# Two transformer layers with gated attention branches, feed-forward and final norm

A Trainium2 kernel in raw Bass, and a series of changes to it. Each change is traced through the code, then its result is given.

Each engine runs its own program, a loop over `LAYERS`, and the programs are ordered only by counted semaphores. The sync engine loads 132 weight chunks per layer into a four-slot ring `w_raw`; the scalar engine copies each into `w_top`, the vector engine puts the remainder into `w_rem`, and the tensor engine forms three products per weight block from these and the split activations, such as `h_hi` and `h_lo`. A layer goes through 18 projection tiles, the 12 steps of `MIX` for compressed attention and gates, five attention turns of 16 tiles, the branch merge, the output projection and the feed-forward part. The eight PSUM banks are shared by all of these, and `w_used`, `lin_evac` and similar counts tell when a bank has been filled or read. After the layers a last sum of squares over `x` gives the final norm.

## The inputs

The reference program's inputs, by name, type and shape:

~~~text
x: float32 [1, 512, 1024]
attn_norm: float32 [2, 1024]
w_in: float32 [2, 1024, 5400]
b_in: float32 [2, 5400]
pool_w: float32 [2, 4, 64, 64]
pool_scale: float32 [2, 256]
cmp_pos: float32 [2, 2, 32, 64]
cmp_w1: float32 [2, 2, 2048, 256]
cmp_b1: float32 [2, 2, 256]
cmp_w2: float32 [2, 2, 256, 64]
cmp_b2: float32 [2, 2, 64]
w_br_pool: float32 [2, 256, 1024]
w_br_nsa: float32 [2, 512, 1024]
w_br_moba: float32 [2, 256, 1024]
w_out: float32 [2, 1024, 1024]
ffn_norm: float32 [2, 1024]
w_gate: float32 [2, 1024, 2816]
w_up: float32 [2, 1024, 2816]
w_down: float32 [2, 2816, 1024]
final_norm: float32 [1024]
~~~

## The kernel

This version passes the check below. Parts that the changes do not touch are left out, as marked.

~~~python
from contextlib import ExitStack
import concourse.bass as bass
from concourse import mybir
ALU = mybir.AluOpType
ACT = mybir.ActivationFunctionType
AX = mybir.AxisListType
F32 = mybir.dt.float32
F32R = mybir.dt.float32r
BF16 = mybir.dt.bfloat16
ds = bass.ds
P = 128
D = 1024
S = 512
LAYERS = 2
DK = D // P
QT = S // P
HD = 64
FF = 2816
FT = FF // P
EPS = 1e-6
NEG = -1e30
QSCALE = HD ** -0.5
CMP_STRIDE = 16
NCMP = (S - 32) // CMP_STRIDE + 1
NC_PAD = 32
GELU_A = 0.044715
GELU_B = 0.7978845608028654
CH = 1024
RING = 4
C_F1, C_MIX, C_AT, C_BR, C_OUT, C_GU, C_DN, NCH = 0, 18, 30, 50, 58, 66, 110, 132
MIX = "GkkGkkGvvvvG"
MIX_G = MIX.count("G")
GATE_AHEAD = 2
K_END, V_END = MIX.rindex("k"), MIX.rindex("v")
NLIN = 43
F1 = [(768, "kc", 0), (896, "vc", 0), (1024, "k", 0), (1280, "k", 1), (1816, "k", 2), (1944, "k", 3),
      (256, "q", 0), (384, "q", 1), (512, "q", 2), (640, "q", 3), (1560, "q", 4), (1688, "q", 5),
      (1152, "v", 0), (1408, "v", 1), (2072, "v", 2), (2200, "v", 3), (0, "u", 0), (128, "u", 1)]
ROPED = [c for c, t in enumerate(F1) if t[1] in ("kc", "k", "q")]
VTILES = [c for c, t in enumerate(F1) if t[1] == "v"]
NG_COL, NG, GT_W = 1536, 24, 32
BG_COL = 2328
V_AN, V_B1N, V_BNG, V_BG, V_PS, V_FN, V_CB2, V_POS, V_CB2V, NV = 0, 8, 26, 27, 51, 53, 61, 62, 94, 158
W_NG, W_2K, W_2V, W_PW, NSW = 0, 192, 448, 576, 832
K_ID, K_ONE, K_COS, K_SIN, K_CM0, K_CM1, K_INV, K_INVW, NK = 0, 128, 256, 768, 1280, 1408, 1536, 1568, 1570
POOL_SQ = 6
DVE_LINKS, POOL_LINKS = 58, 30
def trunk(nc, xT, weights, vectors, small, hidden_bias, consts, causal, final_norm, out):
    KB = 1024
    base = 16640
    at = {}
    def place(name, shape, dt, offset):
        at[name] = offset
        return nc.alloc_sbuf_tensor_at(name, shape, dt, offset=base + offset)
# ... lines 55 to 135 left out
    with ExitStack() as ctx:
        def sem(name):
            return ctx.enter_context(nc.semaphore(name))
        bank = [ctx.enter_context(nc.psum_tensor(f"bank{b}", [P, S], F32)) for b in range(8)]
# ... lines 140 to 233 left out
        class Chain:
            def __init__(self, eng, s, l, per_layer):
                self.eng, self.s, self.base, self.k, self.per = eng, s, l * per_layer, 0, per_layer
            def link(self, ins):
                ins.then_inc(self.s, 1)
                self.k += 1
                self.eng.wait_ge(self.s, self.base + self.k)
            def enter(self, i, n, step, first=0):
                self.outer = (self.base, self.k, n, step, first)
                self.base = self.base + i * step
                self.k -= first * step
            def leave(self):
                base, k, n, step, first = self.outer
                assert self.k - k == step - first * step, (self.s, self.k - k)
                self.base, self.k = base, k + n * step
            def end(self):
                assert self.k == self.per, (self.s, self.k)
        def flat_rows(dram, i):
            return dram[ds(i, 1)].rearrange("a p n -> p (a n)")
        def settle(eng):
            eng.sem_inc(passed, 1)
        def flat(ap):
            return ap.rearrange("p a s -> p (a s)")
        block = ctx.enter_context(nc.Block())
        @block.sync
        def _(sp):
            sp.dma_start(x[:, 0:2, :], xT[:, 0:2, :]).then_inc(x_first, 16)
            with sp.Fori(0, LAYERS) as l:
                sp.wait_ge(h_ready, 16 * l + 1)
                sp.dma_start(vec[:], flat_rows(vectors, l)).then_inc(small_in, 16)
                def loads(first, n):
                    with sp.Fori(0, n // RING) as i:
                        for j in range(RING):
                            slot = (first + j) % RING
                            sp.wait_ge(w_used, NCH * l + RING * i + (first + j + 1))
                            sp.dma_start(w_raw[:, slot, :], flat_rows(weights, NCH * l + RING * i + (first + j))
                                         ).then_inc(raw_in[slot], 16)
                def stack_tokens(kv):
                    if kv == 0:
                        sp.wait_ge(roped, 11 * l + 1)
                    else:
                        sp.wait_ge(y_done, NLIN * l + 2)
                        sp.wait_ge(cb_ready, 2 * l + 1)
                    for g in range(2):
                        src = cmp_src[HD * g:HD * g + HD, kv, :]
                        sp.dma_start(cmp_x[0:HD, g, :], src).then_inc(cx_in, 16)
                        sp.dma_start(cmp_x[HD:P, g, 0:S - 1], src[:, 1:S]).then_inc(cx_in, 16)
                def load_one(c, i=None):
                    at_c = NCH * l + c if i is None else NCH * l + RING * i + c
                    sp.wait_ge(w_used, at_c + 1)
                    sp.dma_start(w_raw[:, c % RING, :], flat_rows(weights, at_c)).then_inc(raw_in[c % RING], 16)
                def stage(s, q_src, kv_tile, heads):
                    sp.dma_start(st_q[:, s, :], q_src).then_inc(staged[s], 16)
                    for half, g in enumerate(heads):
                        sp.dma_start(st_k[HD * half:HD * half + HD, s, :],
                                     ks[HD * g:HD * g + HD, kv_tile, :]).then_inc(staged[s], 16)
                        sp.dma_start(st_v[:, s, :, HD * half:HD * half + HD],
                                     vs[:, :, kv_tile, HD * g:HD * g + HD]).then_inc(staged[s], 16)
                def turn(i, q_srcs, kv_tiles, heads):
                    for j in range(RING):
                        load_one(C_AT + RING + j, i)
                        if j % 2:
                            s = j // 2
                            sp.wait_ge(at_pv, 80 * l + 16 * i + (8 * s + 8 + 2))
                            stage(s, q_srcs[s], kv_tiles[s], heads)
# ... lines 299 to 326 left out
        def _(pe):
# ... lines 328 to 332 left out
            pe.wait_ge(const_in, 48)
            def split_product(dst, top, rem, hi, lo, first, last, skip=False):
                nc.tensor.matmul(dst, top, hi, start=first, stop=False, skip_group_check=skip)
                nc.tensor.matmul(dst, rem, hi, start=False, stop=False, skip_group_check=skip)
                return nc.tensor.matmul(dst, top, lo, start=False, stop=last, skip_group_check=skip)
            def column_tile(slot, dst, hi, lo, k0=0, k1=DK, each=None):
                for k in range(k0, k1):
                    if each is not None:
                        each(k)
                    mm = split_product(dst, w_top[:, slot, k * P:k * P + P], w_rem[:, slot, k * P:k * P + P],
                                       hi[:, k, :], lo[:, k, :], k == k0, k == k1 - 1)
                return mm
            def sum_squares(norm):
                pe.wait_ge(ssq_ready, POOL_SQ * norm + POOL_SQ)
                nc.tensor.matmul(bank[7][:], ones, ssq[:], start=True, stop=False)
                pe.wait_ge(sq_sum, norm + 1)
                nc.tensor.matmul(bank[7][:], ones, sq_a[:, 0, :], start=False, stop=True).then_inc(ms_done, 1)
            with pe.Fori(0, LAYERS) as l:
                def turn_v(n):
                    pe.wait_ge(y_done, NLIN * l + VTILES[n] + 1)
                    if n >= 2:
                        pe.wait_ge(v_ready, 4 * l + n - 1)
                    for t in range(QT):
                        mm = nc.tensor.transpose(bank[4 + n % 2][:, t * P:t * P + P],
                                                 vt[:, n % 2, t * P:t * P + P], ident)
                    mm.then_inc(vt_done, 1)
                for c in range(18):
                    pe.wait_ge(w_ready, NCH * l + c + 1)
                    if c >= 4:
                        pe.wait_ge(lin_evac, NLIN * l + c - 3)
                    each = (lambda k: pe.wait_ge(h_ready, 16 * l + k + 2)) if c == 0 else None
                    column_tile(c % RING, bank[c % 4][:], h_hi, h_lo, each=each).then_inc(w_used, 1)
                    if c == 2:
                        sum_squares(2 * l)
                    if c - 2 in VTILES:
                        turn_v(VTILES.index(c - 2))
                pe.wait_ge(ng_split, l + 1)
                pe.wait_ge(lin_evac, NLIN * l + 15)
                for k in range(DK):
                    mm = split_product(bank[2][0:NG, :], ng_hi[:, k * NG:k * NG + NG], ng_lo[:, k * NG:k * NG + NG],
                                       h_hi[:, k, :], h_lo[:, k, :], k == 0, k == DK - 1)
                mm.then_inc(ng_done, 1)
                def hidden_chunk(c, kv, q):
                    pe.wait_ge(w_ready, NCH * l + c + 1)
                    for jj in range(4):
                        top, rem = (w[:, c % RING, jj * 256:jj * 256 + 256] for w in (w_top, w_rem))
# ... lines 379 to 382 left out
                        mm = nc.tensor.matmul(dst, lo, top, start=False, stop=q == 3 and jj == 3)
                    mm.then_inc(w_used, 1)
                def turn_hidden(kv):
                    pe.wait_ge(gelu_done, 2 * l + kv + 1)
                    for m in range(2):
                        mm = nc.tensor.matmul(bank[7 - kv][:, 256 + m * 2 * NCMP:256 + (m + 1) * 2 * NCMP],
                                              hid[0:2 * NCMP, 1, m * P:m * P + P], ident[0:2 * NCMP, 0:2 * NCMP],
                                              start=True, stop=True)
                    mm.then_inc(ht_done, 1)
                gate_n, hidden_n = 0, 0
                for m, kind in enumerate(MIX):
                    c = C_MIX + m
                    if kind == "G":
                        pe.wait_ge(w_ready, NCH * l + c + 1)
                        pe.wait_ge(lin_evac, NLIN * l + 19 + gate_n - 3)
                        column_tile(c % RING, bank[(19 + gate_n) % 4][:], h_hi, h_lo).then_inc(w_used, 1)
                        gate_n += 1
                    else:
# ... lines 401 to 406 left out
                    if m == 2:
                        pe.wait_ge(d_ready, 2 * l + 2)
                        pe.wait_ge(v_ready, 4 * l + 4)
                        for t in range(2):
                            nc.tensor.matmul(bank[4 + t][:], sw[:, W_PW + t * P:W_PW + t * P + P], pool_d[:, t, :],
                                             start=True, stop=True).then_inc(py_done, 1)
                        pe.wait_ge(y_done, NLIN * l + 19)
                        settle(pe)
                        for t in range(QT):
                            mm = nc.tensor.transpose(bank[6][:, t * NG:t * NG + NG], ng_sig[0:NG, t * P:t * P + P],
                                                     ident[0:NG, 0:NG])
                        mm.then_inc(ngt_done, 1)
                    if m == K_END + 1:
                        turn_hidden(0)
                        pe.wait_ge(ht_ready, 2 * l + 1)
                        pe.wait_ge(a_ready, 2 * l + 2)
                        for half in range(2):
                            mm = nc.tensor.matmul(bank[4][:, 0:2 * NCMP], sw[:, W_2K + half * P:W_2K + half * P + P],
                                                  hidT[:, 0, half * 2 * NCMP:(half + 1) * 2 * NCMP],
                                                  start=half == 0, stop=half == 1)
                        mm.then_inc(kc_done, 1)
                    if m == K_END + 2:
                        pe.wait_ge(kc_ready, l + 1)
                        pe.wait_ge(roped, 11 * l + 11)
                        for qt in range(QT):
                            for h in range(8):
                                half = HD * (h % 2)
                                col = (qt * 4 + h // 2) * NC_PAD
                                mm = nc.tensor.matmul(bank[5 - h % 2][:, col:col + NC_PAD],
                                                      qs[half:half + HD, h // 2, qt * P:qt * P + P],
                                                      kcmp[half:half + HD, h // 4, :], start=True, stop=True)
                        mm.then_inc(cs_done, 1)
                def gate_steps(i, t):
                    j, k0 = t // 4, 2 * (t % 4)
                    c = C_AT + j
                    if k0 == 0:
                        pe.wait_ge(w_ready, NCH * l + RING * i + (c + 1))
                        pe.wait_ge(lin_evac, NLIN * l + RING * i + (19 + MIX_G + j - 1))
                    for k in (k0, k0 + 1):
                        mm = split_product(bank[7 - j % 2][:], w_top[:, c % RING, k * P:k * P + P],
                                           w_rem[:, c % RING, k * P:k * P + P], h_hi[:, k, :], h_lo[:, k, :],
                                           k == 0, k == DK - 1)
                    if k0 == DK - 2:
                        mm.then_inc(w_used, 1)
                for t in range(GATE_AHEAD):
                    gate_steps(0, t)
                turn_hidden(1)
                pe.wait_ge(ht_ready, 2 * l + 2)
                for g in range(2):
                    for a in range(4):
                        for m in range(2):
                            mm = nc.tensor.matmul(bank[6][32 * a:32 * a + NCMP, g * HD:g * HD + HD],
                                                  hidT[:, 1, (m * 2 + g) * NCMP:(m * 2 + g + 1) * NCMP],
                                                  sw[:, W_2V + m * HD:W_2V + m * HD + HD], start=m == 0, stop=m == 1)
                mm.then_inc(vc_done, 1)
                pe.wait_ge(cp_ready, l + 1)
                for quad in range(2):
                    for qt in range(QT):
# ... lines 465 to 469 left out
                pe.wait_ge(cpt_ready, 2 * l + 2)
                pe.wait_ge(lin_evac, NLIN * l + 19 + MIX_G)
                for pair in range(4):
                    half = HD * (pair % 2)
# ... lines 474 to 476 left out
                def scores(i, t):
                    s, half, qt = t // 8, HD * (t // 4 % 2), t % 4
                    if t % 8 == 0:
                        pe.wait_ge(staged[s], 400 * l + 80 * i + 80)
                    pe.wait_ge(at_exp, 80 * l + 16 * i + (t + 1))
                    n = (qt + 1) * P
                    nc.tensor.matmul(bank[t % 2][:, 0:n], st_q[half:half + HD, s, qt * P:qt * P + P],
                                     st_k[half:half + HD, s, 0:n], start=True, stop=False)
                    nc.tensor.matmul(bank[t % 2][:, qt * P:n], k16[:, 0, :], k16[:, 1, :],
                                     start=False, stop=True).then_inc(at_s, 1)
                def turn_probs(i, t):
                    pe.wait_ge(at_exp, 80 * l + 16 * i + (t + 1 + 2))
                    pe.wait_ge(at_ca if t % 2 else at_cd, 40 * l + 8 * i + (t // 2 + 1))
                    for kt in range(t % 4 + 1):
                        mm = nc.tensor.transpose(bank[2 + t % 2][:, kt * P:kt * P + P],
                                                 probs[:, t % 2, kt * P:kt * P + P], ident)
                    mm.then_inc(at_t, 1)
                def tile_out(i, t, first=False, last=False):
                    h, qt = t // 4, t % 4
                    pe.wait_ge(at_ca if t % 2 else at_cd, 40 * l + 8 * i + (t // 2 + 2))
# ... lines 497 to 503 left out
                        mm = nc.tensor.matmul(bank[4 + h % 2][:, qt * HD:qt * HD + HD], pT[:, t % 2, kt, :],
                                              st_v[:, h // 2, kt, HD * (h % 2):HD * (h % 2) + HD],
                                              start=kt == 0, stop=kt == qt)
                    mm.then_inc(at_pv, 1)
                def pair_out(i, dst, branches):
                    pe.wait_ge(at_scale, 20 * l + 4 * i + (2 * branches[-1] + 2 + 2))
                    pe.wait_ge(at_o, 6 * l + i + 1)
                    for qt in range(QT):
                        for s in branches:
                            mm = nc.tensor.matmul(dst[:, qt * P:qt * P + P], o_row[:, s, qt, :], ident,
                                                  start=s == branches[0], stop=s == branches[-1])
                    mm.then_inc(ot_done, 1)
                def attention_turn(i, first, last):
                    for t in range(16):
                        if t + 1 < 16:
                            scores(i, t + 1)
                        elif not last:
                            scores(i + 1, 0)
                        if t == 0 and first:
                            pe.wait_ge(co_ready, l + 1)
                        turn_probs(i, t)
                        if t >= 1:
                            tile_out(i, t - 1, first, last)
                        elif not first:
                            tile_out(i - 1, 15)
                        if t == 2 and not first:
                            pair_out(i - 1, bank[5], (0, 1))
                        if t == 10 and last:
                            pair_out(i, bank[5], (0,))
                        if t >= GATE_AHEAD or not first:
                            gate_steps(i, t)
                scores(0, 0)
                attention_turn(0, True, False)
                with pe.Fori(1, 4) as i:
                    attention_turn(i, False, False)
                attention_turn(4, False, True)
                tile_out(4, 15)
                pair_out(4, bank[0], (1,))
                for n in range(DK):
                    pe.wait_ge(w_ready, NCH * l + C_BR + n + 1)
                    if n >= 2:
                        pe.wait_ge(br_mul, 8 * l + n - 1)
                    each = (lambda k: pe.wait_ge(abc_ready, 8 * l + k + 1)) if n == 0 else None
                    slot, b = (C_BR + n) % RING, 3 * (n % 2)
                    column_tile(slot, bank[b][:], abc_hi, abc_lo, 0, 2, each)
                    column_tile(slot, bank[b + 1][:], abc_hi, abc_lo, 2, 6, each)
                    column_tile(slot, bank[b + 2][:], abc_hi, abc_lo, 6, 8, each).then_inc(w_used, 1)
                def out_products(n, k0, k1):
                    slot = (C_OUT + n) % RING
                    for k in range(k0, k1):
# ... lines 554 to 558 left out
                    if k1 == DK:
                        mm.then_inc(w_used, 1)
                for n in range(2):
                    pe.wait_ge(w_ready, NCH * l + C_OUT + n + 1)
                    out_products(n, 0, DK - 1)
                for n in range(2):
                    out_products(n, DK - 1, DK)
                for n in range(2, DK):
                    pe.wait_ge(w_ready, NCH * l + C_OUT + n + 1)
                    pe.wait_ge(x_ready, 16 * l + 8 + n - 1)
                    out_products(n, 0, DK)
                def gate_up(i, j, each=None):
                    pe.wait_ge(w_ready, NCH * l + 4 * i + (C_GU + j + 1))
                    pe.wait_ge(gu_evac, 44 * l + 4 * i + (j + 1))
                    column_tile((C_GU + j) % RING, bank[j][:], h_hi, h_lo, each=each).then_inc(w_used, 1)
                for j in range(4):
                    gate_up(0, j, (lambda k: pe.wait_ge(h_ready, 16 * l + 8 + k + 2)) if j == 0 else None)
# ... lines 576 to 580 left out
                pe.wait_ge(gu_evac, 44 * l + 48)
                def down(slot, hi, lo, first, last):
                    for n in range(DK):
                        mm = split_product(bank[n][:], w_top[:, slot, n * P:n * P + P],
                                           w_rem[:, slot, n * P:n * P + P], hi, lo, first, last)
                        if last and n < DK - 1:
                            mm.then_inc(dn_done, 1)
                    mm.then_inc(w_used, 1)
                def down_static(f):
                    pe.wait_ge(w_ready, NCH * l + C_DN + f + 1)
                    pe.wait_ge(f_ready, FT * l + f + 1)
                    down((C_DN + f) % RING, act_hi[:, f, :], act_lo[:, f, :], f == 0, f == FT - 1)
                down_static(0)
                down_static(1)
                with pe.Fori(0, 4) as i:
                    for j in range(4):
                        pe.wait_ge(w_ready, NCH * l + 4 * i + (C_DN + 2 + j + 1))
                        pe.wait_ge(f_ready, FT * l + 4 * i + (2 + j + 1))
                        down((C_DN + 2 + j) % RING, flat(act_hi[:, ds(4 * i + (2 + j), 1), :]),
                             flat(act_lo[:, ds(4 * i + (2 + j), 1), :]), False, False)
                for f in range(18, FT):
                    down_static(f)
            for k in range(DK):
                pe.wait_ge(sq_act, 4 * LAYERS + k + 1)
                ins = nc.tensor.matmul(bank[0][:], ones, sq_a[:, k % 2, :], start=k == 0, stop=k == DK - 1)
                ins.then_inc(ms_done if k == DK - 1 else sq_used, 1)
        @block.scalar
        def _(act):
            act.sem_inc(at_exp, 2)
            act.sem_inc(at_ca, 1)
            act.dma_start(probs[:, 0, 0:P], causal).then_inc(const_in, 16)
            act.dma_start(kon[:], consts).then_inc(const_in, 16)
            act.dma_start(fn[:], final_norm).then_inc(const_in, 16)
            act.dma_start(x[:, 2:DK, :], xT[:, 2:DK, :]).then_inc(x_rest, 16)
            act.wait_ge(eps_set, 6)
            act.wait_ge(x_first, 16)
            def root(count, b=7):
                act.wait_ge(ms_done, count)
                nc.scalar.activation(rstd[:], bank[b][:], ACT.Sqrt, bias=epsb[:, 0:1], scale=1.0 / D
                                     ).then_inc(std_done, 1)
            with act.Fori(0, LAYERS) as l:
                act_order = Chain(act, act_chain, l, 16)
                act.wait_ge(small_in, 16 * l + 16)
                def prep(c, i=None):
                    slot = c % RING
                    if i is None:
                        act.wait_ge(raw_in[slot], 16 * (NCH // RING) * l + 16 * (c // RING + 1))
                    else:
                        act.wait_ge(raw_in[slot], 16 * (NCH // RING) * l + 16 * i + 16 * (c // RING + 1))
                    nc.scalar.copy(w_top[:, slot, :], w_raw[:, slot, :]).then_inc(w_split_hi, 1)
                def norm_tile(k, norm):
                    act.wait_ge(x_ready, 16 * l + 8 * norm + k + 1)
                    if k >= 2:
                        act.wait_ge(h_ready, 16 * l + 8 * norm + k)
                    g = vec[:, (V_FN if norm else V_AN) + k:(V_FN if norm else V_AN) + k + 1]
                    act_order.link(nc.scalar.activation(tmp[:, k % 2, :], x[:, k, :], ACT.Identity, scale=g))
                    nc.scalar.copy(h_hi[:, k, :], tmp[:, k % 2, :]).then_inc(xg_done, 1)
                def squares(norm):
                    act.wait_ge(ms_done, norm + 1)
                    for k in range(POOL_SQ, DK):
                        act.wait_ge(x_ready, 8 * norm + k + 1)
                        nc.scalar.activation(sq_a[:, k - POOL_SQ, :], x[:, k, :], ACT.Square).then_inc(sq_act, 1)
                prep(0)
                for k in range(DK):
# ... lines 645 to 654 left out
                def blocks_hi(kv):
                    act.wait_ge(cb_ready, 2 * l + kv + 1)
                    nc.scalar.copy(cmp_bhi[:, kv], cmp_b[:, kv]).then_inc(cb_hi, 1)
                roped_n = 0
                for c in range(18):
# ... lines 660 to 662 left out
                    t_in, bias = tmp[:, c % 2, :], vec[:, V_B1N + c:V_B1N + c + 1]
                    act.wait_ge(lin_evac, NLIN * l + c + 1)
                    if kind in ("kc", "k", "q"):
                        s = roped_n % 2
# ... lines 667 to 673 left out
                        else:
                            nc.scalar.activation(r_in[:, s, :], t_in, ACT.Identity, bias=bias).then_inc(y_done, 1)
                        act.wait_ge(y_done, NLIN * l + c + 1)
                        for quarter in range(4):
                            other = 32 * (quarter ^ 1)
# ... lines 679 to 691 left out
                    if c == 16:
                        blocks_hi(0)
                act.wait_ge(lin_evac, NLIN * l + 19)
                act.wait_ge(gb_done, l + 1)
                nc.scalar.activation(ng_sig[0:NG, :], tmp[0:NG, 0, :], ACT.Tanh, bias=gb[0:NG, 0:1], scale=0.5
                                     ).then_inc(y_done, 1)
                gate_n = 0
                for m, kind in enumerate(MIX):
# ... lines 700 to 704 left out
                    if kind == "G":
                        act.wait_ge(lin_evac, NLIN * l + 19 + gate_n + 1)
                        nc.scalar.activation(gates[:, gate_n, :], tmp[:, (19 + gate_n) % 2, :], ACT.Tanh,
                                             bias=gb[:, gate_n + 1:gate_n + 2], scale=0.5).then_inc(y_done, 1)
                        gate_n += 1
                    if m == 4:
                        blocks_hi(1)
                    if m == 3:
                        for t in range(2):
                            act.wait_ge(py_done, 2 * l + 2)
                            nc.scalar.activation(a_out[:, t, :], bank[4 + t][:], ACT.Identity,
                                                 scale=vec[:, V_PS + t:V_PS + t + 1]).then_inc(a_ready, 1)
                    if m == K_END + 4:
                        act.wait_ge(cs_arg, l + 1)
                        nc.scalar.activation(cmp_p[:], cmp_s[:], ACT.Exp).then_inc(cs_exp, 1)
                for quad in range(2):
                    act.wait_ge(cpt_done, 2 * l + quad + 1)
                    nc.scalar.copy(pcT[:, quad, :], bank[5 - quad][:]).then_inc(cpt_ready, 1)
                act.wait_ge(co_done, l + 1)
                for pair in range(4):
                    ins = nc.scalar.copy(o_cmp[:, pair, :], bank[2 + pair][:])
                ins.then_inc(co_ready, 1)
                def exp_tile(i, t):
                    n = (t % 4 + 1) * P
                    act.wait_ge(at_max, 80 * l + 16 * i + (t + 1))
                    act.wait_ge(at_t, 80 * l + 16 * i + (t + 1))
                    nc.scalar.activation(probs[:, t % 2, 0:n], bank[t % 2][:, 0:n], ACT.Exp,
                                         bias=row_max[:, t % 2:t % 2 + 1],
                                         accum_out=row_sum[:, t // 4 % 4, 0, t % 4:t % 4 + 1]).then_inc(at_exp, 1)
                def turn(i, last):
                    for t in range(16):
# ... lines 736 to 749 left out
                        if t % 4 == 3:
                            act.wait_ge(lin_evac, NLIN * l + RING * i + (19 + MIX_G + j + 1))
                            nc.scalar.activation(flat(gates[:, ds(RING * i + (MIX_G + j), 1), :]),
                                                 tmp[:, (19 + MIX_G + j) % 2, :], ACT.Tanh,
# ... lines 754 to 763 left out
                def merged_hi(n):
                    act.wait_ge(br_sum, 8 * l + n + 1)
                    nc.scalar.activation(mg_hi[:, n, :], br_m[:, n % 2, :], ACT.Copy, scale=0.5).then_inc(br_hi, 1)
# ... lines 767 to 778 left out
                def ffn_hi(i, s):
                    act.wait_ge(fa_ready, FT * l + 2 * i + (s + 1))
                    nc.scalar.copy(flat(act_hi[:, ds(2 * i + s, 1), :]), f_a[:, s, :]).then_inc(fa_hi, 1)
# ... lines 782 to 795 left out
            for k in range(DK):
# ... lines 797 to 799 left out
                else:
                    act.wait_ge(ms_done, 2 * LAYERS + 1)
                nc.scalar.activation(sq_a[:, k % 2, :], x[:, k, :], ACT.Square).then_inc(sq_act, 1)
            root(2 * LAYERS + 2, 0)
        @block.vector
        def _(dve):
# ... lines 806 to 819 left out
            def reciprocal_root(count):
                dve.wait_ge(std_done, count)
                nc.vector.reciprocal(rstd[:], rstd[:]).then_inc(rstd_done, 1)
                dve.wait_ge(rstd_done, count)
                settle(dve)
            with dve.Fori(0, LAYERS) as l:
                order = Chain(dve, dve_chain, l, DVE_LINKS)
                dve.wait_ge(small_in, 16 * l + 16)
                def prep(c, i=None):
                    slot = c % RING
                    dve.wait_ge(w_split_hi, NCH * l + (c + 1) if i is None else NCH * l + 4 * i + (c + 1))
                    nc.vector.tensor_tensor(w_rem[:, slot, :], w_raw[:, slot, :], w_top[:, slot, :], ALU.subtract
                                            ).then_inc(w_ready, 1)
                def norm_tile(k, norm):
                    dve.wait_ge(xg_done, 16 * l + 8 * norm + k + 1)
                    nc.vector.tensor_tensor(h_lo[:, k, :], tmp[:, k % 2, :], h_hi[:, k, :], ALU.subtract
                                            ).then_inc(h_ready, 1)
                def squares(norm):
                    dve.wait_ge(sq_act, 2 * norm + 2)
                    nc.vector.tensor_tensor(sq_a[:, 0, :], sq_a[:, 0, :], sq_a[:, 1, :], ALU.add).then_inc(sq_sum, 1)
                prep(0)
                for k in range(DK):
# ... lines 842 to 854 left out
                def blocks_rest(kv):
                    dve.wait_ge(cb_hi, 2 * l + kv + 1)
                    nc.vector.tensor_tensor(cmp_blo[:, kv], cmp_b[:, kv], cmp_bhi[:, kv], ALU.subtract
                                            ).then_inc(cb_lo, 1)
                def store_v(n):
                    dve.wait_ge(vt_done, 4 * l + n + 1)
                    nc.vector.tensor_copy(vs[:, :, n, :], bank[4 + n % 2][:].rearrange("p (t f) -> p t f", t=QT)
                                          ).then_inc(v_ready, 1)
                def pool_difference(t):
                    dve.wait_ge(pool_sum, 2 * l + t + 1)
                    for half, total in ((0, pool_b), (1, pool_c)):
# ... lines 866 to 870 left out
                        ins = nc.vector.scalar_tensor_tensor(
                            out=pool_d[r, t, 16:S], in0=total[r, 32:16 + S], scalar=kon[r, K_INVW + t:K_INVW + t + 1],
                            in1=pool_u[r, 32:16 + S], op0=ALU.mult, op1=ALU.subtract)
                    ins.then_inc(d_ready, 1)
                for c in range(18):
                    dve.wait_ge(w_used, NCH * l + c + 1 + RING)
                    if c >= 2:
                        dve.wait_ge(y_done, NLIN * l + c - 1)
                    nc.vector.tensor_tensor(tmp[:, c % 2, :], bank[c % 4][:], rstd[:], ALU.mult).then_inc(lin_evac, 1)
                    if 1 <= c < 17:
                        prep(c + 3)
# ... lines 882 to 886 left out
                pool_difference(0)
                dve.wait_ge(ng_done, l + 1)
                dve.wait_ge(y_done, NLIN * l + 17)
                nc.vector.tensor_tensor(tmp[0:NG, 0, :], bank[2][0:NG, :], rstd[0:NG, :], ALU.mult
                                        ).then_inc(lin_evac, 1)
                def gate_tile(n, i=None):
                    if i is None:
                        c, b = C_MIX + [m for m, kind in enumerate(MIX) if kind == "G"][n], (19 + n) % 4
                        dve.wait_ge(w_used, NCH * l + c + 1 + RING)
                        dve.wait_ge(y_done, NLIN * l + 19 + n - 1)
                    else:
                        j = n - MIX_G
                        b = 7 - j % 2
                        dve.wait_ge(w_used, NCH * l + RING * i + (C_AT + j + 1 + RING))
                        dve.wait_ge(y_done, NLIN * l + RING * i + (19 + n - 1))
                    nc.vector.tensor_tensor(tmp[:, (19 + n) % 2, :], bank[b][:], rstd[:], ALU.mult
                                            ).then_inc(lin_evac, 1)
                def gelu(kv):
                    c = C_MIX + (V_END if kv else K_END)
                    dve.wait_ge(w_used, NCH * l + c + 1 + RING)
                    dve.wait_ge(bias_in, 16 * l + 16)
                    u, t_, th = (hid[0:2 * NCMP, b, :] for b in range(3))
                    order.link(nc.vector.tensor_tensor(u, bank[7 - kv][0:2 * NCMP, 0:256], cb1[0:2 * NCMP, kv, :],
                                                       ALU.add))
                    order.link(nc.vector.tensor_tensor(t_, u, u, ALU.mult))
# ... lines 912 to 916 left out
                def store_hidden(kv):
                    dve.wait_ge(ht_done, 2 * l + kv + 1)
                    nc.vector.tensor_scalar(hidT[:, kv, :], bank[7 - kv][:, 256:256 + 4 * NCMP], 0.5, None, ALU.mult
                                            ).then_inc(ht_ready, 1)
# ... lines 921 to 924 left out
                for m, kind in enumerate(MIX):
                    prep(C_MIX + m + 2)
                    if m == 4:
                        blocks_rest(1)
                    if m == 3:
                        dve.wait_ge(ngt_done, l + 1)
                        nc.vector.tensor_scalar(gt[:, :, 0:NG],
                                                bank[6][:, 0:QT * NG].rearrange("p (q g) -> p q g", q=QT), 0.5, 0.5,
                                                ALU.mult, ALU.add).then_inc(gt_ready, 1)
                    if m == K_END + 1:
                        gelu(0)
                    if kind == "G":
                        gate_tile(gate_n)
                        gate_n += 1
                    if m == K_END + 1:
                        store_hidden(0)
                        dve.wait_ge(kc_done, l + 1)
                        nc.vector.tensor_scalar(kcmp[:, :, 0:NCMP],
                                                bank[4][:, 0:2 * NCMP].rearrange("p (g n) -> p g n", g=2),
                                                vec[:, V_CB2:V_CB2 + 1], None, ALU.add).then_inc(kc_ready, 1)
                    if m == K_END + 3:
                        dve.wait_ge(cs_done, l + 1)
                        for odd in range(2):
                            order.link(nc.vector.tensor_tensor(
                                cmp_s[:, :, odd:8:2, :],
                                bank[5 - odd][:].rearrange("p (q h n) -> p q h n", q=QT, h=4),
                                cm_neg.unsqueeze(2).to_broadcast([P, QT, 4, NC_PAD]), ALU.add))
                        order.link(nc.vector.tensor_reduce(st_c[:, 0, :], s3, AX.X, ALU.max))
                        nc.vector.tensor_tensor(s3, s3, st_c[:, 0, :].unsqueeze(2).to_broadcast([P, 32, NC_PAD]),
                                                ALU.subtract).then_inc(cs_arg, 1)
                    if m == V_END:
                        dve.wait_ge(cs_exp, l + 1)
                        for qt in range(QT):
# ... lines 958 to 972 left out
                for g in range(2):
                    for a in range(4):
                        r = slice(32 * a, 32 * a + NCMP)
                        ins = nc.vector.tensor_tensor(vcmp[r, g, HD * (a % 2):HD * (a % 2) + HD],
                                                      bank[6][r, g * HD:g * HD + HD], vec[r, V_CB2V:V_CB2V + HD],
                                                      ALU.add)
                ins.then_inc(vc_ready, 1)
                def max_tile(i, t):
                    n = (t % 4 + 1) * P
                    dve.wait_ge(at_s, 80 * l + 16 * i + (t + 1))
                    nc.vector.tensor_reduce(row_max[:, t % 2:t % 2 + 1], bank[t % 2][:, 0:n], AX.X, ALU.max, negate=True
                                            ).then_inc(at_max, 1)
                def scale_head(i, h):
# ... lines 986 to 992 left out
                    nc.vector.tensor_tensor(
                        o_row[:, h // 2, :, half:half + HD],
                        bank[4 + h % 2][:, 0:QT * HD].rearrange("p (q f) -> p q f", q=QT),
                        scale.unsqueeze(2).to_broadcast([P, QT, HD]), ALU.mult).then_inc(at_scale, 1)
                def turn(i, first, last):
                    for t in range(16):
                        if t + 1 < 16:
# ... lines 1000 to 1043 left out
                def merged_rest(n):
                    dve.wait_ge(br_hi, 8 * l + n + 1)
                    nc.vector.scalar_tensor_tensor(out=mg_lo[:, n, :], in0=br_m[:, n % 2, :], scalar=0.5,
                                                   in1=mg_hi[:, n, :], op0=ALU.mult, op1=ALU.subtract
                                                   ).then_inc(m_ready, 1)
                for n in range(DK):
                    prep(C_BR + n + 2)
                    dve.wait_ge(w_used, NCH * l + C_BR + n + 1 + RING)
                    if n >= 2:
                        dve.wait_ge(br_sum, 8 * l + n - 1)
                    for b in range(3):
                        ins = nc.vector.scalar_tensor_tensor(
                            out=br_t[:, 3 * (n % 2) + b, :], in0=gates[:, 8 * b + n, :], scalar=1.0,
                            in1=bank[3 * (n % 2) + b][:], op0=ALU.add, op1=ALU.mult)
                    ins.then_inc(br_mul, 1)
                    if n >= 1:
                        merged_rest(n - 1)
# ... lines 1061 to 1071 left out
                def ffn_rest(i, s):
                    dve.wait_ge(fa_hi, FT * l + 2 * i + (s + 1))
                    nc.vector.tensor_tensor(flat(act_lo[:, ds(2 * i + s, 1), :]), f_a[:, s, :],
                                            flat(act_hi[:, ds(2 * i + s, 1), :]), ALU.subtract).then_inc(f_ready, 1)
# ... lines 1076 to 1105 left out
            def squares(order, norm):
                pool.wait_ge(ms_done, norm + 1)
                settle(pool)
                order.link(nc.gpsimd.memset(ssq[:], 0.0))
                for k in range(POOL_SQ):
                    pool.wait_ge(x_ready, 8 * norm + k + 1)
                    order.link(nc.gpsimd.tensor_tensor(sq[:], x[:, k, :], x[:, k, :], ALU.mult))
                    nc.gpsimd.tensor_tensor(ssq[:], ssq[:], sq[:], ALU.add).then_inc(ssq_ready, 1)
                    pool.wait_ge(ssq_ready, POOL_SQ * norm + k + 1)
                    settle(pool)
# ... lines 1116 to 1119 left out
                def blocks(kv):
                    pool.wait_ge(cx_in, 128 * l + 64 * kv + 64)
                    for b in range(2):
                        src = cmp_x[:, :, 16 * b:16 * b + 16 * NCMP].rearrange("p g (n r) -> p r g n", r=16)[:, 0:16:2]
                        pos = vec[:, V_POS + 16 * kv + 8 * b:V_POS + 16 * kv + 8 * b + 8]
                        ins = nc.gpsimd.tensor_tensor(
                            cmp_b[:, kv, 8 * b:8 * b + 8, :].rearrange("p j (g n) -> p j g n", g=2), src,
                            pos.unsqueeze(2).unsqueeze(3).to_broadcast([P, 8, 2, NCMP]), ALU.add)
                    ins.then_inc(cb_ready, 1)
# ... lines 1129 to 1149 left out
                        def window(dst, src, shift):
                            return nc.gpsimd.tensor_tensor(dst[:, 16:16 + S], src[:, 16:16 + S],
                                                           src[:, 16 - shift:16 + S - shift], ALU.add)
# ... lines 1153 to 1178 left out
def tiles_by_k(w):
    k = w.shape[0] // P
    return w.reshape(k, P, -1).transpose(1, 0, 2).reshape(P, -1)
# ... lines 1182 to 1248 left out
def kernel(**inputs):
# ... lines 1250 to 1261 left out
    args = [nc.dram_tensor(name, v.shape, mybir.dt.from_np(v.dtype), kind="ExternalInput").ap()
            for name, v in arrays.items()]
    out = nc.dram_tensor("out", (P, DK, S), F32, kind="ExternalOutput").ap()
# ... lines 1265 to 1269 left out
~~~

## The check

Each version is built for the chip and then run in the instruction-level simulator with its race detector on. The run must end, and the outputs must be finite and agree with the reference within bounds. A version can fail by a data race (a PSUM bank conflict among them), a semaphore race, a deadlock, NaN or inf, wrong values, a read of memory that it has not written, or a refusal by the build. The simulator fills memory that was never written with NaN and refuses most reads of bytes that still belong to an earlier tile.

## Change 1, to the kernel above

~~~diff
--- before.py
+++ after.py
@@ -714,7 +714,7 @@
                             act.wait_ge(py_done, 2 * l + 2)
                             nc.scalar.activation(a_out[:, t, :], bank[4 + t][:], ACT.Identity,
                                                  scale=vec[:, V_PS + t:V_PS + t + 1]).then_inc(a_ready, 1)
-                    if m == K_END + 4:
+                    if m == K_END + 5:
                         act.wait_ge(cs_arg, l + 1)
                         nc.scalar.activation(cmp_p[:], cmp_s[:], ACT.Exp).then_inc(cs_exp, 1)
                 for quad in range(2):
~~~

The scalar engine's `Exp` from `cmp_s` into `cmp_p` moves one step later in its `MIX` loop, to `m == K_END + 5`. Two things are to be checked: whether the vector engine's wait on `cs_exp` at `m == V_END` can be met without the scalar engine first needing later vector work, and whether `cmp_s` keeps its values from `cs_arg` until the `Exp` reads it.

`MIX` is `GkkGkkGvvvvG`, so `K_END` is 5 and `V_END` is 10. The `Exp` stands at scalar step 10, and the vector engine waits for `cs_exp` at its own step 10. The `Exp` waits for `cs_arg`, raised at vector step `K_END + 3` = 8. The scalar engine's third gate, at step 6, needs `lin_evac` at 22, given at vector step 6; its fourth gate, at step 11, stands behind the `Exp`. The load of chunk 30, which vector step 10 prepares, needs `w_used` at 31, so chunk 26, whose `w_ready` comes from vector step 6. All that the `Exp` needs precedes the vector engine's wait.

`cmp_s` is filled by the adds of `cm_neg` at vector step 8, and `then_inc(cs_arg, 1)` sits on the closing subtract of that block. The block runs again only in the next layer, behind `dve.wait_ge(cs_exp, l + 1)`, and `cs_exp` rises when the `Exp` completes. The values stay in place until they are read.

Verdict: it passes the check.

Result: the version passed the check.

## Change 2, on top of change 1

~~~diff
--- before.py
+++ after.py
@@ -28,9 +28,8 @@
 CH = 1024
 RING = 4
 C_F1, C_MIX, C_AT, C_BR, C_OUT, C_GU, C_DN, NCH = 0, 18, 30, 50, 58, 66, 110, 132
-MIX = "GkkGkkGvvvvG"
+MIX = "GkkkkGvGvvvG"
 MIX_G = MIX.count("G")
-GATE_AHEAD = 2
 K_END, V_END = MIX.rindex("k"), MIX.rindex("v")
 NLIN = 43
 F1 = [(768, "kc", 0), (896, "vc", 0), (1024, "k", 0), (1280, "k", 1), (1816, "k", 2), (1944, "k", 3),
@@ -254,6 +253,8 @@
             eng.sem_inc(passed, 1)
         def flat(ap):
             return ap.rearrange("p a s -> p (a s)")
+        def halves(ap):
+            return ap.rearrange("(a b p) s -> a b p s", a=2, b=2)
         block = ctx.enter_context(nc.Block())
         @block.sync
         def _(sp):
@@ -418,6 +419,7 @@
                         mm.then_inc(ngt_done, 1)
                     if m == K_END + 1:
                         turn_hidden(0)
+                    if m == K_END + 2:
                         pe.wait_ge(ht_ready, 2 * l + 1)
                         pe.wait_ge(a_ready, 2 * l + 2)
                         for half in range(2):
@@ -425,7 +427,7 @@
                                                   hidT[:, 0, half * 2 * NCMP:(half + 1) * 2 * NCMP],
                                                   start=half == 0, stop=half == 1)
                         mm.then_inc(kc_done, 1)
-                    if m == K_END + 2:
+                    if m == K_END + 3:
                         pe.wait_ge(kc_ready, l + 1)
                         pe.wait_ge(roped, 11 * l + 11)
                         for qt in range(QT):
@@ -436,20 +438,6 @@
                                                       qs[half:half + HD, h // 2, qt * P:qt * P + P],
                                                       kcmp[half:half + HD, h // 4, :], start=True, stop=True)
                         mm.then_inc(cs_done, 1)
-                def gate_steps(i, t):
-                    j, k0 = t // 4, 2 * (t % 4)
-                    c = C_AT + j
-                    if k0 == 0:
-                        pe.wait_ge(w_ready, NCH * l + RING * i + (c + 1))
-                        pe.wait_ge(lin_evac, NLIN * l + RING * i + (19 + MIX_G + j - 1))
-                    for k in (k0, k0 + 1):
-                        mm = split_product(bank[7 - j % 2][:], w_top[:, c % RING, k * P:k * P + P],
-                                           w_rem[:, c % RING, k * P:k * P + P], h_hi[:, k, :], h_lo[:, k, :],
-                                           k == 0, k == DK - 1)
-                    if k0 == DK - 2:
-                        mm.then_inc(w_used, 1)
-                for t in range(GATE_AHEAD):
-                    gate_steps(0, t)
                 turn_hidden(1)
                 pe.wait_ge(ht_ready, 2 * l + 2)
                 for g in range(2):
@@ -513,6 +501,18 @@
                             mm = nc.tensor.matmul(dst[:, qt * P:qt * P + P], o_row[:, s, qt, :], ident,
                                                   start=s == branches[0], stop=s == branches[-1])
                     mm.then_inc(ot_done, 1)
+                def gate_steps(i, t):
+                    j, k0 = t // 4, 2 * (t % 4)
+                    c = C_AT + j
+                    if k0 == 0:
+                        pe.wait_ge(w_ready, NCH * l + RING * i + (c + 1))
+                        pe.wait_ge(lin_evac, NLIN * l + RING * i + (19 + MIX_G + j - 1))
+                    for k in (k0, k0 + 1):
+                        mm = split_product(bank[6 + j % 2][:], w_top[:, c % RING, k * P:k * P + P],
+                                           w_rem[:, c % RING, k * P:k * P + P], h_hi[:, k, :], h_lo[:, k, :],
+                                           k == 0, k == DK - 1)
+                    if k0 == DK - 2:
+                        mm.then_inc(w_used, 1)
                 def attention_turn(i, first, last):
                     for t in range(16):
                         if t + 1 < 16:
@@ -530,8 +530,7 @@
                             pair_out(i - 1, bank[5], (0, 1))
                         if t == 10 and last:
                             pair_out(i, bank[5], (0,))
-                        if t >= GATE_AHEAD or not first:
-                            gate_steps(i, t)
+                        gate_steps(i, t)
                 scores(0, 0)
                 attention_turn(0, True, False)
                 with pe.Fori(1, 4) as i:
@@ -896,7 +895,7 @@
                         dve.wait_ge(y_done, NLIN * l + 19 + n - 1)
                     else:
                         j = n - MIX_G
-                        b = 7 - j % 2
+                        b = 6 + j % 2
                         dve.wait_ge(w_used, NCH * l + RING * i + (C_AT + j + 1 + RING))
                         dve.wait_ge(y_done, NLIN * l + RING * i + (19 + n - 1))
                     nc.vector.tensor_tensor(tmp[:, (19 + n) % 2, :], bank[b][:], rstd[:], ALU.mult
@@ -936,13 +935,13 @@
                     if kind == "G":
                         gate_tile(gate_n)
                         gate_n += 1
-                    if m == K_END + 1:
+                    if m == K_END + 2:
                         store_hidden(0)
                         dve.wait_ge(kc_done, l + 1)
                         nc.vector.tensor_scalar(kcmp[:, :, 0:NCMP],
                                                 bank[4][:, 0:2 * NCMP].rearrange("p (g n) -> p g n", g=2),
                                                 vec[:, V_CB2:V_CB2 + 1], None, ALU.add).then_inc(kc_ready, 1)
-                    if m == K_END + 3:
+                    if m == K_END + 4:
                         dve.wait_ge(cs_done, l + 1)
                         for odd in range(2):
                             order.link(nc.vector.tensor_tensor(
~~~

The change reorders `MIX`, shifts the compressed-score steps to match, drops `GATE_AHEAD`, swaps the attention gates' banks and adds a helper `halves`. Two things are to be checked: whether the vector engine has finished reading the `vc_done` products in `bank[6]` before `gate_steps` first writes there, and whether the waits on `ht_ready`, `kc_ready`, `cs_done` and `cs_exp` form no cycle under the new step numbers.

The vector engine reads the `vc_done` products in eight adds into `vcmp`, and `max_tile` is issued only after them. `gate_steps(0, 0)` writes `bank[6]` behind `turn_probs(0, 0)`, which in layer 0 waits for `at_exp` at 3. Two counts come from `act.sem_inc(at_exp, 2)`; the third is `exp_tile(0, 0)`, which waits for `at_max` from `max_tile(0, 0)`. The Trainium skill's page "PSUM — Partial Sum Buffer" states that VectorE's queue is strict FIFO, so the eight reads are over. `gate_tile` uses the same `6 + j % 2`.

`K_END` is now 4 and `V_END` 10. Tensor step 5 gives `ht_done`, vector step 6 `ht_ready`, tensor step 6 `kc_done`, vector step 6 `kc_ready`, tensor step 7 `cs_done`, vector step 8 `cs_arg`, scalar step 9 `cs_exp`, and vector step 10 waits for it. Tensor steps 6 and 7 need `w_ready` at 25 and 26, from vector steps 4 and 5. Each wait looks back along this chain, so no circle closes.

Verdict: it passes the check.

Result: the version passed the check.

## Change 3, on top of change 2

~~~diff
--- before.py
+++ after.py
@@ -253,8 +253,6 @@
             eng.sem_inc(passed, 1)
         def flat(ap):
             return ap.rearrange("p a s -> p (a s)")
-        def halves(ap):
-            return ap.rearrange("(a b p) s -> a b p s", a=2, b=2)
         block = ctx.enter_context(nc.Block())
         @block.sync
         def _(sp):
@@ -895,7 +893,7 @@
                         dve.wait_ge(y_done, NLIN * l + 19 + n - 1)
                     else:
                         j = n - MIX_G
-                        b = 6 + j % 2
+                        b = 7 - j % 2
                         dve.wait_ge(w_used, NCH * l + RING * i + (C_AT + j + 1 + RING))
                         dve.wait_ge(y_done, NLIN * l + RING * i + (19 + n - 1))
                     nc.vector.tensor_tensor(tmp[:, (19 + n) % 2, :], bank[b][:], rstd[:], ALU.mult
~~~

The change deletes the helper `halves` and makes `gate_tile` pick `bank[7 - j % 2]` instead of `bank[6 + j % 2]` for the attention gates. Two things are to be checked: whether no remaining code calls `halves`, and whether the bank that `gate_tile` reads after its wait on `w_used` holds the finished product `gate_steps` wrote for the same `j`.

The edit that brought in `halves` added a definition and no call, and no line older than the helper can call it. A Python definition emits no instruction, so its removal changes nothing in any queue.

`gate_steps` writes `bank[6 + j % 2][:]`, so `j` = 0 fills `bank[6]`, while `gate_tile` with `7 - j % 2` reads `bank[7]` for it. In the first turn of layer 0 the read waits for `w_used` at 35, which the last matmul of `gate_steps(0, 3)` gives. The tensor engine goes on to step `t` = 4, where `j` is 1 and six matmuls write `bank[7]` on all 128 partitions. Their waits are `w_ready` at 32 and `lin_evac` at 23. The last `MIX` gate makes `lin_evac` 23, and this read makes it 24, so neither side waits for the other. The Trainium skill's page "PSUM — Partial Sum Buffer" makes two engines on one bank and quadrant at the same time an error, reads included.

The read would also take a product that is not the gate's. That shows only after the collision.

Verdict: it fails with a data race.

Result: the version failed with a data race.

~~~text
PsumBankConflict: PSUM bank conflict (core 0): DVE READ(bank7) and the earlier PE WRITE(bank7) both use PSUM bank 7, partitions 0-31, and nothing orders them: the earlier instruction is PE instruction #801 and engine DVE is only synchronized with PE instructions through #788. Two engines may not access one 2048-byte PSUM bank within the same 32-partition quadrant at the same time, reads included and whether or not their bytes overlap (here partitions 0-127 on PE and 0-127 on DVE): the bank is one single-ported RAM per partition and the hardware does not arbitrate. On trn2 the NEFF runs to completion and NRT reports TRAINIUM_NC_ERROR_TYPE_PSUM_COLLISION (NRT_EXEC_COMPLETED_WITH_ERR, code 1004), a colliding read can return corrupted data and a colliding Activation or DVE write is mostly dropped; measured for every pairing of a PE write, an Activation read or write and a DVE read or write in one block, clean across quadrants and across banks. Order the two with a semaphore wait, or put them on different banks. (neuron-cc's scheduler fences such pairs, in a pass concourse does not run; Tile serializes the accesses to each PSUM bank.)
[cut]
~~~

## Change 4, to the kernel above

~~~diff
--- before.py
+++ after.py
@@ -425,7 +425,7 @@
                                                   hidT[:, 0, half * 2 * NCMP:(half + 1) * 2 * NCMP],
                                                   start=half == 0, stop=half == 1)
                         mm.then_inc(kc_done, 1)
-                    if m == K_END + 2:
+                    if m == K_END + 3:
                         pe.wait_ge(kc_ready, l + 1)
                         pe.wait_ge(roped, 11 * l + 11)
                         for qt in range(QT):
~~~

The tensor engine's compressed-score matmuls, which end in `cs_done`, move one step later in its `MIX` loop, to `m == K_END + 3`. Two things are to be checked: whether the tensor engine can reach them while the vector engine waits on `cs_done` at its own `m == K_END + 3`, and whether `bank[4]` and `bank[5]` are free from these matmuls until the vector engine has read the scores.

With `K_END` = 5 the score matmuls stand at tensor step 8, and the vector engine waits for `cs_done` at its own step 8. Tensor step 7 uses chunk 25 and needs `w_ready` at 26, from vector step 5; step 8 uses chunk 26 and needs 27, from `prep(26)` at vector step 6. The matmuls then wait for `kc_ready`, also from vector step 6. The tensor engine thus arrives on vector work that ends before step 8.

`kc_ready` follows the vector engine's read of `bank[4]`, and `a_ready`, awaited at tensor step 6, follows the scalar engine's reads of `bank[4]` and `bank[5]`. `cs_done` is on the last of 32 matmuls, and the Trainium skill's page "TensorE: Matmul & The Clock Gate" states that matmuls complete in program order. The vector engine reads both banks in adds that `order.link` waits for. Tensor step 11 needs `w_ready` at 30, from `prep(29)` at vector step 9, so the `cp_ready` stage, after the loop, finds both banks read.

Verdict: it passes the check.

Result: the version passed the check.

## Change 5, on top of change 2

~~~diff
--- before.py
+++ after.py
@@ -253,8 +253,6 @@
             eng.sem_inc(passed, 1)
         def flat(ap):
             return ap.rearrange("p a s -> p (a s)")
-        def halves(ap):
-            return ap.rearrange("(a b p) s -> a b p s", a=2, b=2)
         block = ctx.enter_context(nc.Block())
         @block.sync
         def _(sp):
@@ -601,7 +599,7 @@
                     down_static(f)
             for k in range(DK):
                 pe.wait_ge(sq_act, 4 * LAYERS + k + 1)
-                ins = nc.tensor.matmul(bank[0][:], ones, sq_a[:, k % 2, :], start=k == 0, stop=k == DK - 1)
+                ins = nc.tensor.matmul(bank[7][:], ones, sq_a[:, k % 2, :], start=k == 0, stop=k == DK - 1)
                 ins.then_inc(ms_done if k == DK - 1 else sq_used, 1)
         @block.scalar
         def _(act):
~~~

The change deletes the helper `halves` and sends the final norm's sum of squares to `bank[7]` instead of `bank[0]`. Two things are to be checked: whether the last layer's `down` product in `bank[7]` has been read before the first of these matmuls overwrites it, and whether the closing `root(2 * LAYERS + 2, 0)` reads the bank in which the sum was accumulated.

In the last `down` call the product for `n` goes to `bank[n]`: `dn_done` is raised for `n` = 0 to 6, and `w_used` by the final matmul, into `bank[7]`. The next matmul is the `ones` matmul for `k` = 0, now also into `bank[7]`. It waits for `sq_act` at 4 * 2 + 0 + 1 = 9, the square of `x[:, 0, :]`, and the one for `k` = 1 waits for 10, the square of `x[:, 1, :]`. Those tiles take their sums from banks 0 and 1, signalled 21 and 18 matmuls before the end. The sum for `x[:, 7, :]` comes from `bank[7]` and has to precede only the eighth square, count 16. Nothing orders the vector engine's read of `bank[7]` before the first matmuls that write it, so the two engines race on that bank.

`root(2 * LAYERS + 2, 0)` passes `b` = 0 and takes `bank[0][:]`, where the new sum is not. This second fault comes later: the root waits for `ms_done` at 6, raised by the eighth matmul alone.

Verdict: it fails with a data race.

Result: the version failed with a data race.

~~~text
PsumBankConflict: PSUM bank conflict (core 0): DVE READ(bank7) and the earlier PE WRITE(bank7) both use PSUM bank 7, partitions 0-31, and nothing orders them: the earlier instruction is PE instruction #7578 and engine DVE is only synchronized with PE instructions through #7576. Two engines may not access one 2048-byte PSUM bank within the same 32-partition quadrant at the same time, reads included and whether or not their bytes overlap (here partitions 0-127 on PE and 0-127 on DVE): the bank is one single-ported RAM per partition and the hardware does not arbitrate. On trn2 the NEFF runs to completion and NRT reports TRAINIUM_NC_ERROR_TYPE_PSUM_COLLISION (NRT_EXEC_COMPLETED_WITH_ERR, code 1004), a colliding read can return corrupted data and a colliding Activation or DVE write is mostly dropped; measured for every pairing of a PE write, an Activation read or write and a DVE read or write in one block, clean across quadrants and across banks. Order the two with a semaphore wait, or put them on different banks. (neuron-cc's scheduler fences such pairs, in a pass concourse does not run; Tile serializes the accesses to each PSUM bank.)
[cut]
~~~
